# A change to a kernel

A Trainium2 kernel in raw Bass. Each change is traced through the code before it is run; then its result is given, and at the end why.

## The inputs

From the reference program:

~~~python
D_MODEL = 1024
BATCH = 1
SEQ = 256
DEPTH = 2
GRID_W = 64
CTX_LEN = 256
EPS = 1e-6
ROPE_BASE = 10000.0
QBLOCK = 128
N_MOD = 6
MLA_HEADS = 4
MLA_Q_RANK = 256
MLA_KV_RANK = 128
MLA_NOPE = 64
MLA_ROPE = 32
MLA_V = 64
MLA_SCALE = (MLA_NOPE + MLA_ROPE) ** -0.5
SWA_HEADS = 4
SWA_KV_HEADS = 2
SWA_HEAD_DIM = 64
SWA_WINDOW = 128
SWA_SCALE = SWA_HEAD_DIM ** -0.5
DIFF_HEADS = 4
DIFF_QK = 32
DIFF_V = 64
DIFF_SCALE = DIFF_QK ** -0.5
POOL_WINDOWS = (2, 4, 8, 16)
POOL_GROUP = 64
MIX_A = MLA_HEADS * MLA_V
MIX_B = SWA_HEADS * SWA_HEAD_DIM
MIX_C = DIFF_HEADS * DIFF_V
MIX_D = len(POOL_WINDOWS) * POOL_GROUP
D_MIX = MIX_A + MIX_B + MIX_C + MIX_D
IN_SIZES = (MLA_Q_RANK, MLA_KV_RANK, MLA_ROPE,
            SWA_HEADS * SWA_HEAD_DIM, SWA_KV_HEADS * SWA_HEAD_DIM, SWA_KV_HEADS * SWA_HEAD_DIM,
            2 * DIFF_HEADS * DIFF_QK, 2 * DIFF_HEADS * DIFF_QK, DIFF_HEADS * DIFF_V,
            MIX_D)
D_IN = sum(IN_SIZES)
N_EXPERT_GROUPS = 4
D_EXPERT = 512
def setup_inputs(seed: int = 0) -> dict:
    key = jax.random.key(seed)
    ks = jax.random.split(key, 24)
    f32 = jnp.float32
    def nrm(k, shape, scale):
        return jax.random.normal(k, shape, f32) * scale
    return {
        "x": nrm(ks[0], (BATCH, SEQ, D_MODEL), 1.0),
        "c": nrm(ks[1], (BATCH, D_MODEL), 1.0),
        "ctx": nrm(ks[2], (BATCH, CTX_LEN, D_MODEL), 1.0),
        "c_ctx": nrm(ks[3], (D_MODEL,), 1.0),
        "ada_w": nrm(ks[4], (DEPTH, D_MODEL, N_MOD * D_MODEL), 0.5 * D_MODEL ** -0.5),
        "ada_b": nrm(ks[5], (DEPTH, N_MOD * D_MODEL), 0.02),
        "norm_g": 1.0 + nrm(ks[6], (DEPTH, 4, D_MODEL), 0.05),
        "w_in": nrm(ks[7], (DEPTH, D_MODEL, D_IN), D_MODEL ** -0.5),
        "mla_q_gain": 1.0 + nrm(ks[8], (DEPTH, MLA_Q_RANK), 0.05),
        "mla_kv_gain": 1.0 + nrm(ks[9], (DEPTH, MLA_KV_RANK), 0.05),
        "mla_w_uq": nrm(ks[10], (DEPTH, MLA_Q_RANK, MLA_HEADS * (MLA_NOPE + MLA_ROPE)), MLA_Q_RANK ** -0.5),
        "mla_w_ukv": nrm(ks[11], (DEPTH, MLA_KV_RANK, MLA_HEADS * (MLA_NOPE + MLA_V)), MLA_KV_RANK ** -0.5),
        "swa_sink": nrm(ks[12], (DEPTH, SWA_HEADS), 0.5),
        "diff_lambda": nrm(ks[13], (DEPTH, 4, DIFF_QK), 0.1),
        "diff_subln": 1.0 + nrm(ks[14], (DEPTH, DIFF_V), 0.05),
        "pool_w": nrm(ks[15], (DEPTH, len(POOL_WINDOWS), POOL_GROUP, POOL_GROUP), POOL_GROUP ** -0.5),
        "pool_scale": 1.0 + nrm(ks[16], (DEPTH, MIX_D), 0.1),
        "w_out": nrm(ks[17], (DEPTH, D_MIX, D_MODEL), D_MIX ** -0.5),
        "router_gw": nrm(ks[18], (DEPTH, D_MODEL, N_EXPERT_GROUPS), D_MODEL ** -0.5),
        "router_gb": nrm(ks[19], (DEPTH, N_EXPERT_GROUPS), 0.01),
        "router_ew": nrm(ks[20], (DEPTH, D_MODEL, N_EXPERTS), D_MODEL ** -0.5),
        "router_eb": nrm(ks[21], (DEPTH, N_EXPERTS), 0.01),
        "exp_w_gu": nrm(ks[22], (DEPTH, N_EXPERTS, D_MODEL, 2 * D_EXPERT), D_MODEL ** -0.5),
        "exp_w_down": nrm(ks[23], (DEPTH, N_EXPERTS, D_EXPERT, D_MODEL), D_EXPERT ** -0.5),
    }
def setup_inputs(seed=0):
    import zlib
    import numpy as np
    out = dict(_drawn_inputs(seed))
    spreads = {}
    factors = {'mla_kv_gain': 8.0,
     'swa_sink': 64.0,
     'router_gb': 3.499,
     'diff_subln': 5.161,
     'router_eb': 5.585}
    for name, (base, spread) in spreads.items():
        noise = np.random.default_rng([zlib.crc32(name.encode()), seed]).standard_normal(out[name].shape)
        drawn = base * np.exp(spread * noise) if base else spread * noise
        out[name] = jnp.asarray(drawn.astype(out[name].dtype))
    for name, factor in factors.items():
        out[name] = (out[name] * factor).astype(out[name].dtype)
    return out
~~~

## The kernel

This version passes the check below. Parts that the changes do not touch are left out, as marked.

~~~python
import concourse.bass as bass
from concourse import mybir
from contextlib import ExitStack
import numpy as np
F32 = mybir.dt.float32
BF16 = mybir.dt.bfloat16
I32 = mybir.dt.int32
ALU = mybir.AluOpType
ACT = mybir.ActivationFunctionType
AX = mybir.AxisListType
ds = bass.ds
P = 128
D = 1024
KD = D // P
SEQ = 256
NTOK = 512
DEPTH = 2
GRID_W = 64
EPS = 1e-6
HEADS = 4
MLA_NOPE, MLA_ROPE, MLA_V = 64, 32, 64
MLA_QK = MLA_NOPE + MLA_ROPE
MLA_SCALE = MLA_QK ** -0.5
SWA_D, SWA_WINDOW = 64, 128
SWA_SCALE = SWA_D ** -0.5
DIFF_QK = 32
# ... lines 27 to 33 stand in the diff
C_CQ, C_CKV, C_KR, C_BQ, C_BK, C_BV, C_DQ, C_DK, C_DV, C_U, C_END = (
# ... lines 35 to 92 left out
    def sem(self, name):
        if name not in self.sems:
            self.sems[name] = self.ctx.enter_context(self.nc.semaphore(name))
        return self.sems[name]
    def mark(self, family, *keys, by=1):
        self.count[family] = self.count.get(family, 0) + by
        for key in keys:
            assert key not in self.where, key
            self.where[key] = (family, self.count[family])
        return self.sem(family), by
    def name(self, family, key):
        self.where[key] = (family, self.count[family])
    def at(self, *key):
        if self.known is None:
            return self.sem("unknown"), 1
        family, n = self.known.where[key]
        return self.sem(family), n
# ... lines 110 to 116 left out
def hybrid_block(nc, A, out, known=None):
    ctx = ExitStack()
    with ctx:
        M = Marks(nc, ctx, known)
        mark, at, sem = M.mark, M.at, M.sem
        def sb(name, shape, dt=F32):
            return ctx.enter_context(nc.sbuf_tensor(name, shape, dt))
# ... lines 124 to 136 stand in the diff
        rows = R1[:, :].rearrange("p (t d) -> p t d", t=4)
        oT = R1[:, :].rearrange("p (k t) -> p k t", k=KD)
        mixT = hT
# ... lines 140 to 174 stand in the diff
        pa = sb("pa", [P, 2, PADW])
# ... lines 176 to 185 left out
        w_pool = sb("w_pool", [P, 2, P])
# ... lines 187 to 211 left out
        spos = sb("spos", [P, 2, 4], I32)
# ... lines 213 to 221 stand in the diff
        RING, B_SUM, B_ADA = 6, 6, 7
        def C(name, rows_=P):
            a, b = CST[name]
            return cst[0:rows_, a:b]
        ident = C("ident")
# ... lines 227 to 234 left out
        def units(L):
            return [(kind, qt, h) for kind in KINDS for qt in range(q_tokens(L) // P) for h in range(HEADS)]
        TILES = {"cq0": (0, 0), "cq1": (P, 0), "ckv": (C_CKV, 1), "kr": (C_KR, 1), "bk": (C_BK - C_BQ, 1), "bq0": (0, 0),
# ... lines 238 to 250 stand in the diff
        for i in range(4):
# ... lines 252 to 254 left out
        n_stage0 = len(items)
        items += [("in", 1, i) for i in range(4)] + [("out", 1, i) for i in range(2)]
        item_no = {it: n for n, it in enumerate(items)}
        def stage_source(it):
            kind, L, i = it
            if kind == "ada":
                r, kk = i // 4, i % 4
                return A["ada_w"][L].rearrange("(p k) n -> p k n", k=KD)[:, 2 * kk:2 * kk + 2, r * 2048:(r + 1) * 2048]
            if kind == "in":
# ... lines 264 to 272 stand in the diff
            return b[:, 0:KD * n].rearrange("p (k n) -> p k n", k=KD)
# ... lines 274 to 277 left out
        def _(pe):
# ... lines 279 to 352 left out
            def rotate(S, L, name, x, kind, lo, hi):
# ... lines 354 to 356 left out
                nc.tensor.matmul(t[lo:hi, 0:SEQ], r[lo:hi, lo:hi], x, start=True, stop=True)\
                    .then_inc(*mark(S, ("filled", "rot", L, name)))
# ... lines 359 to 365 stand in the diff
                for h in range(HEADS):
                    t = take("qa", L, h)
# ... lines 368 to 377 left out
                for j in range(2):
                    t = take("va", L, j)
                    for i in range(2):
                        tt = 2 * j + i
                        mm = nc.tensor.matmul(t[:, i * 256:(i + 1) * 256], ckv[:, tt * P:(tt + 1) * P], wv,
# ... lines 383 to 389 stand in the diff
                U, nq = units(L), q_tokens(L)
                ada, done = ada_plan(L), 0
                def scores(u):
                    kind, qt, h = U[u]
                    nk = NTOK if qt < 2 else SEQ
                    keys, qs = slice(NTOK - nk, NTOK), slice(qt * P, (qt + 1) * P)
                    if kind == "mla":
                        if qt == 0:
                            pe.wait_ge(*at("roped", L, f"qa{h}"))
# ... lines 399 to 405 stand in the diff
                            pe.wait_ge(*at("roped", L, "bq1"))
# ... lines 407 to 415 stand in the diff
                        if qt == 0 and h == 0:
                            pe.wait_ge(*at("dq_split", L, 1))
                            pe.wait_ge(*at("roped", L, "dk1"))
# ... lines 419 to 425 stand in the diff
# ... lines 426 to 430 left out
                def values(u):
                    kind, qt, h = U[u]
                    n, k0 = (4, 0) if qt < 2 else (2, 2)
                    pe.wait_ge(*at("probT", L, u))
                    if qt == 0 and h == 0:
# ... lines 436 to 443 stand in the diff
# ... lines 444 to 466 left out
                if ada:
                    ada_turn(S, 1, 2)
# ... lines 469 to 475 stand in the diff
                S, nq = f"pe_out{L}", q_tokens(L)
                pe.wait_ge(*at("mixT", L))
                for m in range(KD):
                    it = ("out", L, m // 4)
# ... lines 480 to 512 left out
                        mm = nc.tensor.matmul(t[:, tt * 16:tt * 16 + 16], C("before") if i == tt else ones[:, :],
                                              r16[:, 2, i, :], start=(i == 0), stop=(i == last))
                mm.then_inc(*mark(S, ("filled", "rk", L)))
            def experts(L):
# ... lines 517 to 563 stand in the diff
# ... lines 564 to 609 left out
        def _(act):
# ... lines 611 to 644 left out
            def copy(S, dst, job, n=NTOK, lo=0, hi=P, scale=1.0, keys=()):
                src = read(act, *job)[lo:hi, 0:n]
                a(dst, src, ACT.Copy, scale=scale).then_inc(*mark(S, ("read", *job), *keys))
            def project(L):
# ... lines 649 to 651 left out
                for j in range(2):
                    act.wait_ge(*at("read", f"cq{j}", L))
# ... lines 654 to 671 stand in the diff
                        act.wait_ge(*at("pads"))
                    else:
                        act.wait_ge(*at("dg", L - 1, j))
                    src = read(act, f"u{j}", L)
                    ns = nq // SEQ
                    a(up[j][:, 0:ns, 16:16 + SEQ], src[:, 0:nq].rearrange("p (s t) -> p s t", s=ns), ACT.Copy)\
                        .then_inc(*mark(S, ("read", f"u{j}", L)))
# ... lines 679 to 689 stand in the diff
                U, nq = units(L), q_tokens(L)
# ... lines 691 to 760 left out
# ... lines 761 to 784 stand in the diff
                    act.wait_ge(*at("y_sum", L, tt))
                    if tt == 0:
                        act.wait_ge(*at("tab", L))
# ... lines 788 to 846 left out
        def _(v):
# ... lines 848 to 859 left out
            def ada_columns(S, L, r):
# ... lines 861 to 871 left out
                elif r == 1:
                    tt_(amp[L][:, 1, :, :], mod[L][:, 16:24, :], gains(1), ALU.mult).then_inc(*mark(S, ("amp", L, 1)))
                else:
                    tt_(amp[L][:, 3, :, :], mod[L][:, 40:48, :], gains(3), ALU.mult)
# ... lines 876 to 882 stand in the diff
                tt_(rope_s[i][lo:hi, :], t, C("sin_" + kind)[lo:hi, :], ALU.mult).then_inc(*mark(S, ("read", "rot", L, name)))
                v.wait_ge(*at("read", "rot", L, name))
                v.wait_ge(*at("x_cos", L, name))
                tt_(x, rope_c[i][lo:hi, :], rope_s[i][lo:hi, :], ALU.add).then_inc(*mark(S, ("roped", L, name)))
            def latents(L):
# ... lines 888 to 893 left out
                stt(ckv, ckv, vecT[:, 68 + L:69 + L], rstd[:, :], ALU.mult, ALU.mult).then_inc(*mark(S, ("ckvn", L)))
# ... lines 895 to 908 stand in the diff
                U, nq = units(L), q_tokens(L)
                per = len(U) // 3
                ada = ada_plan(L)
# ... lines 912 to 997 left out
            def route(L):
                S, nt = f"v_route{L}", q_tokens(L) // P
                n = [0]
                def step(ins, *keys):
                    n[0] += 1
                    ins.then_inc(*mark(S, ("step", L, n[0]), *keys))
                    v.wait_ge(*at("step", L, n[0]))
# ... lines 1005 to 1058 left out
                step(nc.vector.tensor_copy(tabs[L][:, T_TOTAL:T_TOTAL + 1], e16[:, 2, 15:16]), ("tab", L))
# ... lines 1060 to 1062 left out
                for which in range(2):
                    step(tt_(r16[:, 4, 0:nt, :], r16[:, 3, 0:nt, :], r16[:, which, 0:nt, :], ALU.mult))
                    step(red(s1(11 + which), r16[:, 4, 0:nt, :], AX.X, ALU.add))
                    step(nc.vector.tensor_copy(spos[:, which, 0:nt], s1(11 + which)))
# ... lines 1067 to 1087 stand in the diff
                for tt in range(nt):
                    v.wait_ge(*at("y_gathered", L, tt))
                    ts(ya[:, tt, :], ya[:, tt, :], rs[:, 9, tt:tt + 1], None, ALU.mult).then_inc(*mark(S, ("y1", L, tt)))
# ... lines 1091 to 1149 left out
        def _(g_):
            gt = nc.gpsimd.tensor_tensor
            def cosines(L):
# ... lines 1153 to 1159 stand in the diff
                    if n >= 2:
                        g_.wait_ge(*at("roped", L, order[n - 2]))
                    gt(rope_c[n % 2][lo:hi, :], x, C("cos_" + kind)[lo:hi, :], ALU.mult).then_inc(*mark(S, ("x_cos", L, name)))
            def pooling(L, j):
                S, ns = f"g_pool{L}", q_tokens(L) // SEQ
                n = [0]
                def step(ins, *keys):
                    n[0] += 1
                    ins.then_inc(*mark(S, ("pstep", L, j, n[0]), *keys))
                    g_.wait_ge(*at("pstep", L, j, n[0]))
# ... lines 1170 to 1177 left out
                else:
# ... lines 1179 to 1185 stand in the diff
                step(gt(d[:, 0:ns, :], d[:, 0:ns, :], up[j][:, 0:ns, 16:16 + SEQ], ALU.subtract), ("dg", L, j))
            def route(L):
# ... lines 1188 to 1191 left out
                for which in range(2):
                    g_.wait_ge(*at("slot", L, which))
                    for tt in range(nt):
                        g_.indirect_dma_start(slot_tab[L], bass.IndirectOffsetOnAxis(ap=spos_t[:, 2, which * 4 + tt:which * 4 + tt + 1], axis=0),
# ... lines 1196 to 1221 stand in the diff
                    for which, dst in ((0, ya), (1, yb)):
                        g_.indirect_dma_start(dst[:, tt, :], None, y_rows,
                                              bass.IndirectOffsetOnAxis(ap=spos[:, which, tt:tt + 1], axis=0))\
                            .then_inc(*mark(f"dma_y{L}{tt}", *([("y_gathered", L, tt)] if which else []), by=16))
            nc.gpsimd.memset(zero_tab[:, :], 0).then_inc(*mark("g_start", ("zero_tab",)))
            nc.gpsimd.memset(zeros[:, :], 0.0).then_inc(*mark("g_start", ("zeros",)))
# ... lines 1228 to 1234 stand in the diff
            for L in range(DEPTH):
# ... lines 1236 to 1247 left out
        @block.sync
# ... lines 1249 to 1266 stand in the diff
                lo, hi = (0, n_stage0) if L == 0 else (n_stage0, len(items))
                if L:
                    sp.wait_ge(sem(f"y_done{L - 1}"), total)
# ... lines 1270 to 1274 left out
                for n in (hi - 2, hi - 1):
                    sp.wait_ge(*at("used", n))
                expert(L, 1, 1)()
# ... lines 1278 to 1289 stand in the diff
                sp.dma_start(out[0, tt * P:(tt + 1) * P, :], rows[:, tt, :]).then_inc(*mark("dma_out", by=16))
            sp.wait_ge(sem("dma_out"), 32)
# ... lines 1292 to 1312 left out
~~~

## The check

Each version is built for the chip and then run in the instruction-level simulator with its race detector on. The run must end, and the outputs must be finite and agree with the reference within bounds. A version can fail by a data race, a semaphore race, a deadlock, NaN or inf, wrong values, a read of memory that it has not written, or a refusal by the build. The simulator fills memory that was never written with NaN and refuses most reads of bytes that still belong to an earlier tile.

## Change 1, to the kernel above

~~~diff
--- before.py
+++ after.py
@@ -27,7 +27,8 @@
 DIFF_SCALE = DIFF_QK ** -0.5
 N_EXP, N_GRP, PER_GRP, F_EXP = 16, 4, 4, 512
 BLK = 64
-MAXBLK = (2 * NTOK + N_EXP * (BLK - 1)) // BLK + 2
+MAXBLK = (2 * NTOK + N_EXP * (BLK - 1)) // BLK
+COLS = MAXBLK + 3
 LAM_INIT = [0.8 - 0.6 * float(np.exp(-0.3 * L)) for L in range(DEPTH)]
 NEG = -1e30
 LN_EXP = "natural_log_exp_and_others"
@@ -124,13 +125,14 @@
         def scratch(name, shape, dt=F32):
             return nc.dram_tensor(name, shape, dt, kind="Internal").ap()
         h_rows = [scratch(f"h_rows{L}", (NTOK if L == 0 else SEQ, D)) for L in range(DEPTH)]
-        slot_tab = [scratch(f"slot_tab{L}", (BLK * MAXBLK, 1), I32) for L in range(DEPTH)]
-        y_rows = scratch("y_rows", (BLK * (MAXBLK - 1), D))
-        W = [sb(f"weights{i}", [P, 12 * D]) for i in range(2)]
+        slot_tab = [scratch(f"slot_tab{L}", (BLK * COLS, 1), I32) for L in range(DEPTH)]
+        y_rows = scratch("y_rows", (BLK * (MAXBLK + 1), D))
+        EXP_W = 12 * D
+        W = [sb(f"weights{i}", [P, EXP_W]) for i in range(2)]
         w_gu = [W[i][:, 0:8 * D].rearrange("p (k c h n) -> p k h c n", k=KD, c=2, h=2) for i in range(2)]
         w_gu_in = [W[i][:, 0:8 * D].rearrange("p (k n) -> p k n", k=KD) for i in range(2)]
         w_dn = [W[i][:, 8 * D:12 * D].rearrange("p (k n) -> p k n", k=4) for i in range(2)]
-        stage = [W[1][:, i * 4 * D:(i + 1) * 4 * D] for i in range(3)]
+        stages = [[W[1 - L % 2][:, i * 4 * D:(i + 1) * 4 * D] for i in range(3)] for L in range(DEPTH)]
         xT = sb("xT", [P, KD, NTOK])
         hT = sb("hT", [P, KD, NTOK])
         R1 = sb("R1", [P, 4 * D])
@@ -140,35 +142,34 @@
         def part(region, lo, n, s=None, **kw):
             a = region[:, lo:lo + n]
             return a.rearrange(s, **kw) if s else a
-        A0 = W[0]
+        places = {}
         o = 0
-        qa = part(A0, o, 4 * NTOK, "p (h t) -> p h t", h=4); o += 4 * NTOK
-        ka = part(A0, o, 4 * NTOK, "p (h t) -> p h t", h=4); o += 4 * NTOK
-        bq = part(A0, o, 2 * NTOK, "p (h t) -> p h t", h=2); o += 2 * NTOK
-        bk = part(A0, o, NTOK); o += NTOK
-        dq = part(A0, o, 4 * NTOK, "p (j v t) -> p j v t", j=2, v=2); o += 4 * NTOK
-        dk = part(A0, o, 2 * NTOK, "p (h t) -> p h t", h=2); o += 2 * NTOK
-        va = part(A0, o, 4 * 256, "p (t c) -> p t c", t=4); o += 4 * 256
-        bv = part(A0, o, 4 * P, "p (t c) -> p t c", t=4); o += 4 * P
-        dv = part(A0, o, 4 * 256, "p (t c) -> p t c", t=4); o += 4 * 256
-        dg = part(A0, o, 2 * NTOK, "p (j t) -> p j t", j=2); o += 2 * NTOK
-        assert o <= 12 * D
+        for name, n, s, kw in (("qa", 4 * NTOK, "p (h t) -> p h t", dict(h=4)), ("ka", 4 * NTOK, "p (h t) -> p h t", dict(h=4)),
+                               ("bq", 2 * NTOK, "p (h t) -> p h t", dict(h=2)), ("bk", NTOK, None, {}),
+                               ("dq", 4 * NTOK, "p (j v t) -> p j v t", dict(j=2, v=2)),
+                               ("dk", 2 * NTOK, "p (h t) -> p h t", dict(h=2)), ("va", 4 * 256, "p (t c) -> p t c", dict(t=4)),
+                               ("bv", 4 * P, "p (t c) -> p t c", dict(t=4)), ("dv", 4 * 256, "p (t c) -> p t c", dict(t=4)),
+                               ("dg", 2 * NTOK, "p (j t) -> p j t", dict(j=2))):
+            places[name] = [part(W[L % 2], o, n, s, **kw) for L in range(DEPTH)]
+            o += n
+        assert o <= EXP_W
+        qas, kas, bqs, bks, dqs, dks, vas, bvs, dvs, dgs = places.values()
         prob = [part(R1, i * NTOK, NTOK) for i in range(4)]
         probT = [part(R1, (4 + i) * NTOK, NTOK, "p (k q) -> p k q", k=4) for i in range(2)]
         rope_c = [part(R1, 6 * NTOK + i * SEQ, SEQ) for i in range(2)]
         rope_s = [part(R1, 7 * NTOK + i * SEQ, SEQ) for i in range(2)]
-        xg = R1[0:BLK, 0:D]
-        xgT = part(R1, D, KD * BLK, "p (k s) -> p k s", k=KD)
-        silu_g = part(R1, D + 512, 256)
-        act_rows = part(R1, D + 768, 256)
-        actT = part(R1, 2 * D, 256, "p (c s) -> p c s", c=2)
-        y_sb = part(R1, 2 * D + 256, 512)
+        xg_in = [R1[0:BLK, i * D:(i + 1) * D] for i in range(2)]
+        xg = R1[0:BLK, 2 * D:3 * D]
+        xgT = part(R1, 3 * D, KD * BLK, "p (k s) -> p k s", k=KD)
         ya = hT[:, :, :].rearrange("p k t -> p (k t)").rearrange("p (t d) -> p t d", t=4)
         yb = rows
         lat = sb("lat", [P, 4 * NTOK])
         cq = part(lat, 0, 2 * NTOK, "p (j t) -> p j t", j=2)
         ckv = part(lat, 2 * NTOK, NTOK)
         kr = part(lat, 3 * NTOK, NTOK)
+        y_sb = [part(lat, i * 512, 512) for i in range(2)]
+        silu_g, act_rows = (part(lat, 1024 + i * 256, 256) for i in range(2))
+        actT = part(lat, 1536, 256, "p (c s) -> p c s", c=2)
         om = [part(lat, i * 4 * 256, 4 * 256, "p (q c) -> p q c", q=4) for i in range(2)]
         PADW = 288
         up = [sb(f"up{j}", [P, 2, PADW]) for j in range(2)]
@@ -213,9 +214,9 @@
         spos_t = sb("spos_t", [P, 3, 8], I32)
         zeros = sb("zeros", [P, D // 2])
         tok_id = sb("tok_id", [P, 4], I32)
-        zero_tab = sb("zero_tab", [BLK, MAXBLK], I32)
-        slots = sb("slots", [BLK, MAXBLK], I32)
-        slot_col = sb("slot_col", [BLK, 1], I32)
+        zero_tab = sb("zero_tab", [BLK, COLS], I32)
+        slots = sb("slots", [BLK, COLS], I32)
+        slot_col = sb("slot_col", [BLK, 2], I32)
         tabs = [sb(f"tab{L}", [P, 64], I32) for L in range(DEPTH)]
         T_NB, T_START, T_CUM, T_TOTAL = 0, 16, 32, 48
         psum = ctx.enter_context(nc.psum_tensor("psum", [P, 8, 512], F32))
@@ -238,13 +239,14 @@
                  "bq1": (0, 0), "dq0": (0, 0), "dq1": (P, 0), "dk0": (C_DK - C_DQ, 1), "dk1": (C_DK - C_DQ + P, 1),
                  "u0": (C_U - C_DV, 0), "u1": (C_U - C_DV + P, 0)}
         VALUES = {"bv": (P, range(4)), "dv0": (256, range(2)), "dv1": (256, range(2, 4))}
-        ROPES = {"kr": (kr[64:96, 0:SEQ], "mla", 64, 96), "bk": (bk[:, 0:SEQ], "swa", 0, P)}
-        for j in range(2):
-            ROPES[f"bq{j}"] = (bq[:, j, 0:SEQ], "swa", 0, P)
-            ROPES[f"dq{j}"] = (dq[:, j, 0, 0:SEQ], "diff", 0, P)
-            ROPES[f"dk{j}"] = (dk[:, j, 0:SEQ], "diff", 0, P)
-        for h in range(HEADS):
-            ROPES[f"qa{h}"] = (qa[0:MLA_QK, h, 0:SEQ], "mla", 0, MLA_QK)
+        ROPES = [{"kr": (kr[64:96, 0:SEQ], "mla", 64, 96), "bk": (bks[L][:, 0:SEQ], "swa", 0, P)} for L in range(DEPTH)]
+        for L in range(DEPTH):
+            for j in range(2):
+                ROPES[L][f"bq{j}"] = (bqs[L][:, j, 0:SEQ], "swa", 0, P)
+                ROPES[L][f"dq{j}"] = (dqs[L][:, j, 0, 0:SEQ], "diff", 0, P)
+                ROPES[L][f"dk{j}"] = (dks[L][:, j, 0:SEQ], "diff", 0, P)
+            for i in range(HEADS):
+                ROPES[L][f"qa{i}"] = (qas[L][0:MLA_QK, i, 0:SEQ], "mla", 0, MLA_QK)
         items = []
         for i in range(4):
             items.append(("ada", 0, i))
@@ -264,9 +266,11 @@
                 a, b = IN_CHUNKS[i]
                 return A["w_in"][L].rearrange("(k p) n -> p k n", p=P)[:, :, a:b]
             return A["w_out"][L].rearrange("(k p) n -> p k n", p=P)[:, :, i * 512:(i + 1) * 512]
+        def stage_buffer(n):
+            return stages[0][n % 3] if n < n_stage0 else stages[1][(n - n_stage0) % 3]
         def staged(it):
             kind, L, i = it
-            b = stage[item_no[it] % 3]
+            b = stage_buffer(item_no[it])
             if kind == "ada":
                 return b.rearrange("p (k g n) -> p k g n", k=2, g=4)
             n = IN_CHUNKS[i][1] - IN_CHUNKS[i][0] if kind == "in" else 512
@@ -359,7 +363,7 @@
             def latent_projections(L):
                 S, nq = f"pe_lat{L}", q_tokens(L)
                 for name in ("kr", "bk", "bq0", "bq1"):
-                    x, kind, lo, hi = ROPES[name]
+                    x, kind, lo, hi = ROPES[L][name]
                     rotate(S, L, name, x, kind, lo, hi)
                 pe.wait_ge(*at("small_w", L))
                 pe.wait_ge(*at("cqn", L))
@@ -383,7 +387,7 @@
                                               start=True, stop=True)
                     mm.then_inc(*mark(S, ("filled", "va", L, j)))
                 for name in ("qa0", "qa1", "qa2", "qa3", "dq0", "dk0", "dq1", "dk1"):
-                    x, kind, lo, hi = ROPES[name]
+                    x, kind, lo, hi = ROPES[L][name]
                     rotate(S, L, name, x, kind, lo, hi)
             def mix(L):
                 S = f"pe_mix{L}"
@@ -399,7 +403,7 @@
                             pe.wait_ge(*at("ka", L, h))
                             pe.wait_ge(*at("kr_out", L, h))
                         t = take("s", L, u, 0)
-                        nc.tensor.matmul(t[:, 0:nk], qa[0:MLA_QK, h, qs], ka[0:MLA_QK, h, keys], start=True, stop=True)\
+                        nc.tensor.matmul(t[:, 0:nk], qas[L][0:MLA_QK, h, qs], kas[L][0:MLA_QK, h, keys], start=True, stop=True)\
                             .then_inc(*mark(S, ("filled", "s", L, u, 0)))
                     elif kind == "swa":
                         if qt == 0 and h == 0:
@@ -407,9 +411,9 @@
                         t = take("s", L, u, 0)
                         lo, local = 64 * (h // 2), qt < 2
                         if local:
-                            nc.tensor.matmul(t[:, 0:SEQ], bq[lo:lo + 64, h % 2, qs], bk[lo:lo + 64, 0:SEQ], start=True, stop=False)
+                            nc.tensor.matmul(t[:, 0:SEQ], bqs[L][lo:lo + 64, h % 2, qs], bks[L][lo:lo + 64, 0:SEQ], start=True, stop=False)
                             nc.tensor.matmul(t[:, 0:SEQ], ident16[:, :], band[:, qt * SEQ:(qt + 1) * SEQ], start=False, stop=True)
-                        mm = nc.tensor.matmul(t[:, nk - SEQ:nk], bq[lo:lo + 64, h % 2, qs], bk[lo:lo + 64, SEQ:NTOK],
+                        mm = nc.tensor.matmul(t[:, nk - SEQ:nk], bqs[L][lo:lo + 64, h % 2, qs], bks[L][lo:lo + 64, SEQ:NTOK],
                                               start=True, stop=True)
                         mm.then_inc(*mark(S, ("filled", "s", L, u, 0)))
                     else:
@@ -419,7 +423,7 @@
                         j, lo = h // 2, 64 * (h % 2)
                         for v in range(2):
                             t = take("s", L, u, v)
-                            nc.tensor.matmul(t[:, 0:nk], dq[lo:lo + 64, j, v, qs], dk[lo:lo + 64, j, keys],
+                            nc.tensor.matmul(t[:, 0:nk], dqs[L][lo:lo + 64, j, v, qs], dks[L][lo:lo + 64, j, keys],
                                              start=True, stop=True).then_inc(*mark(S, ("filled", "s", L, u, v)))
                 def turn(u):
                     kind, qt, h = U[u]
@@ -436,8 +440,8 @@
                         pe.wait_ge(*at("v", L, kind))
                     t = take("o", L, u)
                     for i in range(n):
-                        v = {"mla": va[:, k0 + i, h * 64:h * 64 + 64], "diff": dv[:, k0 + i, h * 64:h * 64 + 64],
-                             "swa": bv[:, k0 + i, (h // 2) * 64:(h // 2) * 64 + 64]}[kind]
+                        v = {"mla": vas[L][:, k0 + i, h * 64:h * 64 + 64], "diff": dvs[L][:, k0 + i, h * 64:h * 64 + 64],
+                             "swa": bvs[L][:, k0 + i, (h // 2) * 64:(h // 2) * 64 + 64]}[kind]
                         mm = nc.tensor.matmul(t[:, 0:64], probT[u % 2][:, i, :], v, start=(i == 0), stop=(i == n - 1))
                     mm.then_inc(*mark(S, ("filled", "o", L, u)))
                 def merge(kind):
@@ -469,7 +473,7 @@
                 for j in range(2):
                     pe.wait_ge(*at("dg", L, j))
                     t = take("pool", L, j)
-                    nc.tensor.matmul(t[:, 0:nq], w_pool[:, j, :], dg[:, j, 0:nq], start=True, stop=True)\
+                    nc.tensor.matmul(t[:, 0:nq], w_pool[:, j, :], dgs[L][:, j, 0:nq], start=True, stop=True)\
                         .then_inc(*mark(S, ("filled", "pool", L, j)))
                 merge("diff")
             def project_out(L):
@@ -517,47 +521,66 @@
                 for job in M.order[-RING:]:
                     pe.wait_ge(*at("read", *job))
                 xt_ps, gu_ps, at_ps, y_ps = (psum[:, b, :] for b in range(4))
-                gathered, x_turned, x_ready = sem(f"gathered{L}"), sem(f"x_turned{L}"), sem(f"x_ready{L}")
+                x_rows, x_turned, x_ready = sem(f"x_rows{L}"), sem(f"x_turned{L}"), sem(f"x_ready{L}")
                 gu_done, act_ready = sem(f"gu_done{L}"), sem(f"act_ready{L}")
                 act_turned, actT_ready, y_done = sem(f"act_turned{L}"), sem(f"actT_ready{L}"), sem(f"y_done{L}")
-                def turn_x():
+                def turn_x(g):
+                    pe.wait_ge(x_rows, g + 1)
+                    pe.sem_inc(sem("pe_hold"), 1)
                     for k in range(KD):
                         mm = nc.tensor.transpose(xt_ps[:, k * BLK:(k + 1) * BLK], xg[:, k * P:(k + 1) * P], ident[0:BLK, 0:BLK])
                     mm.then_inc(x_turned, 1)
+                def gate_up(g, place):
+                    pe.wait_ge(x_ready, g + 1)
+                    for k in range(KD):
+                        for j in range(2):
+                            mm = nc.tensor.matmul(gu_ps[64 * j:64 * j + 64, :], xgT[:, k, :], w_gu[place][:, k, j, :, :],
+                                                  start=(k == 0), stop=(k == KD - 1), skip_group_check=True)
+                    mm.then_inc(gu_done, 1)
+                def turn_act(g):
+                    pe.wait_ge(act_ready, g + 1)
+                    for c in range(2):
+                        mm = nc.tensor.transpose(at_ps[:, c * P:(c + 1) * P], act_rows[:, c * P:(c + 1) * P], ident)
+                    mm.then_inc(act_turned, 1)
+                def down(g, place):
+                    pe.wait_ge(actT_ready, g + 1)
+                    for kk in range(4):
+                        for j in range(2):
+                            mm = nc.tensor.matmul(y_ps[64 * j:64 * j + 64, :],
+                                                  actT[:, kk % 2, (kk // 2) * 64:(kk // 2) * 64 + 64],
+                                                  w_dn[place][:, kk, j * 512:(j + 1) * 512],
+                                                  start=(kk == 0), stop=(kk == 3), skip_group_check=True)
+                    mm.then_inc(y_done, 1)
+                turn_x(0)
                 pe.wait_ge(*at("tab", L))
-                pe.wait_ge(gathered, 16)
-                turn_x()
                 with pe.Fori(0, N_EXP // 2) as pair:
                     for par in range(2):
-                        nb = pe.value_load(tabs[L][0:1, ds(pair * 2 + (T_NB + par), 1)], min_val=1, max_val=8)
-                        g0 = pe.value_load(tabs[L][0:1, ds(pair * 2 + (T_START + par), 1)], min_val=0, max_val=MAXBLK - 1)
-                        landed = (pair + (1 + L * (N_EXP // 2))) * 16
-                        for name in ("w_gu_lo", "w_gu_hi", "w_dn"):
-                            pe.wait_ge(sem(f"{name}{par}"), landed)
+                        place = (par + L) % 2
+                        n_blocks = pe.value_load(tabs[L][0:1, ds(pair * 2 + (T_NB + par), 1)], min_val=1, max_val=8)
+                        start = pe.value_load(tabs[L][0:1, ds(pair * 2 + (T_START + par), 1)], min_val=0, max_val=MAXBLK)
+                        pe.wait_ge(sem(f"w_gu{place}"), (pair + (L * (N_EXP // 2) + 1)) * 32)
                         pe.sem_inc(sem("pe_hold"), 1)
-                        with pe.Fori(0, nb) as b:
-                            g = g0 + b
-                            pe.wait_ge(x_ready, g + 1)
-                            for k in range(KD):
-                                for j in range(2):
-                                    mm = nc.tensor.matmul(gu_ps[64 * j:64 * j + 64, :], xgT[:, k, :], w_gu[par][:, k, j, :, :],
-                                                          start=(k == 0), stop=(k == KD - 1), skip_group_check=True)
-                            mm.then_inc(gu_done, 1)
-                            pe.wait_ge(gathered, (g + 2) * 16)
-                            pe.sem_inc(sem("pe_hold"), 1)
-                            turn_x()
-                            pe.wait_ge(act_ready, g + 1)
-                            for c in range(2):
-                                mm = nc.tensor.transpose(at_ps[:, c * P:(c + 1) * P], act_rows[:, c * P:(c + 1) * P], ident)
-                            mm.then_inc(act_turned, 1)
-                            pe.wait_ge(actT_ready, g + 1)
-                            for kk in range(4):
-                                for j in range(2):
-                                    mm = nc.tensor.matmul(y_ps[64 * j:64 * j + 64, :],
-                                                          actT[:, kk % 2, (kk // 2) * 64:(kk // 2) * 64 + 64],
-                                                          w_dn[par][:, kk, j * 512:(j + 1) * 512],
-                                                          start=(kk == 0), stop=(kk == 3), skip_group_check=True)
-                            mm.then_inc(y_done, 1)
+                        gate_up(start, place)
+                        turn_x(start + 1)
+                        if par:
+                            down(start - 1, 1 - place)
+                        else:
+                            with pe.If(pair > 0):
+                                down(start - 1, 1 - place)
+                        turn_act(start)
+                        pe.wait_ge(sem(f"w_dn{place}"), (pair + (L * (N_EXP // 2) + 1)) * 16)
+                        pe.sem_inc(sem("pe_hold"), 1)
+                        with pe.If(n_blocks > 1):
+                            with pe.Fori(start + 1, start + n_blocks) as g:
+                                gate_up(g, place)
+                                turn_x(g + 1)
+                                down(g - 1, place)
+                                turn_act(g)
+                total = pe.value_load(tabs[L][0:1, T_TOTAL:T_TOTAL + 1], min_val=N_EXP, max_val=MAXBLK)
+                down(total - 1, 1 - L % 2)
+                pe.wait_ge(y_done, total)
+                for s in (gu_done, x_turned, act_turned, y_done):
+                    pe.sem_inc(s, 1)
             def combine(L):
                 S, nt = f"pe_comb{L}", q_tokens(L) // P
                 pe.wait_ge(*at("banks_out", L))
@@ -654,18 +677,18 @@
                     square(S, ("cq", L), j, cq[:, j, 0:nq], nq, j)
                 copy(S, ckv, ("ckv", L))
                 copy(S, kr[64:96, :], ("kr", L), lo=64, hi=96, keys=[("tile", L, "kr")])
-                copy(S, bk, ("bk", L), keys=[("tile", L, "bk")])
+                copy(S, bks[L], ("bk", L), keys=[("tile", L, "bk")])
                 finish_rstd(S, ("cq", L), 1, nq, 256, ("xn", L, 1, KD - 1))
                 square(S, ("ckv", L), 0, ckv, NTOK, 0)
-                copy(S, bv[:, :, :].rearrange("p t c -> p (t c)"), ("bv", L), keys=[("v", L, "swa")])
+                copy(S, bvs[L][:, :, :].rearrange("p t c -> p (t c)"), ("bv", L), keys=[("v", L, "swa")])
                 for j in range(2):
-                    copy(S, bq[:, j, 0:nq], (f"bq{j}", L), nq, scale=SWA_SCALE, keys=[("tile", L, f"bq{j}")])
+                    copy(S, bqs[L][:, j, 0:nq], (f"bq{j}", L), nq, scale=SWA_SCALE, keys=[("tile", L, f"bq{j}")])
                 finish_rstd(S, ("ckv", L), 0, NTOK, 128, ("cqn", L))
                 for j in range(2):
-                    copy(S, dq[:, j, 0, 0:nq], (f"dq{j}", L), nq, scale=DIFF_SCALE, keys=[("tile", L, f"dq{j}")])
-                    copy(S, dk[:, j, :], (f"dk{j}", L), keys=[("tile", L, f"dk{j}")])
+                    copy(S, dqs[L][:, j, 0, 0:nq], (f"dq{j}", L), nq, scale=DIFF_SCALE, keys=[("tile", L, f"dq{j}")])
+                    copy(S, dks[L][:, j, :], (f"dk{j}", L), keys=[("tile", L, f"dk{j}")])
                 for j in range(2):
-                    copy(S, dv[:, 2 * j:2 * j + 2, :].rearrange("p t c -> p (t c)"), (f"dv{j}", L),
+                    copy(S, dvs[L][:, 2 * j:2 * j + 2, :].rearrange("p t c -> p (t c)"), (f"dv{j}", L),
                          keys=[("v", L, "diff")] if j else [])
                 for j in range(2):
                     if L == 0:
@@ -679,11 +702,11 @@
             def latent_projections(L):
                 S, nq = f"act_lat{L}", q_tokens(L)
                 for h in range(HEADS):
-                    copy(S, qa[0:MLA_QK, h, 0:nq], ("qa", L, h), nq, hi=MLA_QK, scale=MLA_SCALE, keys=[("tile", L, f"qa{h}")])
+                    copy(S, qas[L][0:MLA_QK, h, 0:nq], ("qa", L, h), nq, hi=MLA_QK, scale=MLA_SCALE, keys=[("tile", L, f"qa{h}")])
                 for h in range(HEADS):
-                    copy(S, ka[0:MLA_NOPE, h, :], ("ka", L, h), hi=MLA_NOPE, keys=[("ka", L, h)])
+                    copy(S, kas[L][0:MLA_NOPE, h, :], ("ka", L, h), hi=MLA_NOPE, keys=[("ka", L, h)])
                 for j in range(2):
-                    copy(S, va[:, 2 * j:2 * j + 2, :].rearrange("p t c -> p (t c)"), ("va", L, j),
+                    copy(S, vas[L][:, 2 * j:2 * j + 2, :].rearrange("p t c -> p (t c)"), ("va", L, j),
                          keys=[("v", L, "mla")] if j else [])
             def mix(L):
                 S = f"act_mix{L}"
@@ -761,24 +784,39 @@
             def experts(L):
                 gu_done, silu_ready = sem(f"gu_done{L}"), sem(f"silu_ready{L}")
                 act_turned, actT_ready, y_done = sem(f"act_turned{L}"), sem(f"actT_ready{L}"), sem(f"y_done{L}")
-                y_copied, y_stored = sem(f"y_copied{L}"), sem(f"y_stored{L}")
+                y_copied = sem(f"y_copied{L}")
+                def silu(g):
+                    act.wait_ge(gu_done, g + 1)
+                    a(silu_g, psum[:, 1, 0:256], ACT.Silu).then_inc(silu_ready, 1)
+                def actT_out(g):
+                    act.wait_ge(act_turned, g + 1)
+                    a(actT[:, :, :].rearrange("p c s -> p (c s)"), psum[:, 2, 0:256], ACT.Copy).then_inc(actT_ready, 1)
+                def y_out(n, par):
+                    act.wait_ge(y_done, n)
+                    act.wait_ge(sem(f"y_stored{par}{L}"), ((n + 1) >> 1) * 32)
+                    a(y_sb[par], psum[:, 3, :], ACT.Copy).then_inc(y_copied, 1)
+                    act.wait_ge(y_copied, n)
+                    for j in range(2):
+                        act.dma_start(y_rows[ds(n * BLK - BLK, BLK), j * 512:(j + 1) * 512], y_sb[par][64 * j:64 * j + 64, :])\
+                            .then_inc(sem(f"y_stored{par}{L}"), 16)
                 act.wait_ge(*at("tab", L))
                 act.wait_ge(*at("y_zero", 1))
-                act.sem_inc(y_stored, 32)
-                total = act.value_load(tabs[L][0:1, T_TOTAL:T_TOTAL + 1], min_val=N_EXP, max_val=MAXBLK - 1)
-                with act.Fori(0, total) as g:
-                    act.wait_ge(gu_done, g + 1)
-                    a(silu_g, psum[:, 1, 0:256], ACT.Silu).then_inc(silu_ready, 1)
-                    act.wait_ge(act_turned, g + 1)
-                    a(actT[:, :, :].rearrange("p c s -> p (c s)"), psum[:, 2, 0:256], ACT.Copy).then_inc(actT_ready, 1)
-                    act.wait_ge(y_done, g + 1)
-                    act.wait_ge(y_stored, (g + 1) * 32)
-                    a(y_sb, psum[:, 3, :], ACT.Copy).then_inc(y_copied, 1)
-                    act.wait_ge(y_copied, g + 1)
-                    for j in range(2):
-                        act.dma_start(y_rows[ds(g * BLK, BLK), j * 512:(j + 1) * 512], y_sb[64 * j:64 * j + 64, :])\
-                            .then_inc(y_stored, 16)
-                act.wait_ge(y_stored, total * 32 + 32)
+                for par in range(2):
+                    act.sem_inc(sem(f"y_stored{par}{L}"), 32)
+                total = act.value_load(tabs[L][0:1, T_TOTAL:T_TOTAL + 1], min_val=N_EXP, max_val=MAXBLK)
+                silu(0)
+                actT_out(0)
+                silu(1)
+                y_out(1, 0)
+                actT_out(1)
+                with act.Fori(1, (total + 1) >> 1) as pair:
+                    for par in range(2):
+                        g = pair * 2 + par
+                        silu(g)
+                        y_out(g, 1 - par)
+                        actT_out(g)
+                y_out(((total + 1) >> 1) * 2, 1)
+                act.sem_inc(sem("hold_act"), 1)
             def combine(L):
                 S, nt = f"act_comb{L}", q_tokens(L) // P
                 for tt in range(nt):
@@ -876,7 +914,7 @@
                     stt(amp[L][:, 2, :, :], mod[L][:, 32:40, :], 1.0, gains(2), ALU.add, ALU.mult).then_inc(*mark(S, ("amp", L, 2)))
             roped = []
             def rope(S, L, name):
-                x, kind, lo, hi = ROPES[name]
+                x, kind, lo, hi = ROPES[L][name]
                 i = len(roped) % 2
                 roped.append((L, name))
                 t = read(v, "rot", L, name)[lo:hi, 0:SEQ]
@@ -895,14 +933,14 @@
                 rope(S, L, "kr")
                 v.wait_ge(*at("roped", L, "kr"))
                 for h in range(HEADS):
-                    nc.vector.tensor_copy(ka[64:96, h, :], kr[64:96, :]).then_inc(*mark(S, ("kr_out", L, h)))
+                    nc.vector.tensor_copy(kas[L][64:96, h, :], kr[64:96, :]).then_inc(*mark(S, ("kr_out", L, h)))
                 for name in ("bk", "bq0", "bq1", "qa0", "qa1", "qa2", "qa3"):
                     rope(S, L, name)
                 for j in range(2):
                     rope(S, L, f"dq{j}")
                     v.wait_ge(*at("roped", L, f"dq{j}"))
-                    ts(dq[:, j, 1, 0:nq], dq[:, j, 0, 0:nq], C("parity")[:, 1:2], None, ALU.mult).then_inc(*mark(S, ("dq_odd", L, j)))
-                    ts(dq[:, j, 0, 0:nq], dq[:, j, 0, 0:nq], C("parity")[:, 0:1], None, ALU.mult).then_inc(*mark(S, ("dq_split", L, j)))
+                    ts(dqs[L][:, j, 1, 0:nq], dqs[L][:, j, 0, 0:nq], C("parity")[:, 1:2], None, ALU.mult).then_inc(*mark(S, ("dq_odd", L, j)))
+                    ts(dqs[L][:, j, 0, 0:nq], dqs[L][:, j, 0, 0:nq], C("parity")[:, 0:1], None, ALU.mult).then_inc(*mark(S, ("dq_split", L, j)))
                     rope(S, L, f"dk{j}")
             def mix(L):
                 S = f"v_mix{L}"
@@ -1067,21 +1105,23 @@
                     q = spos_t[:, :, which * 4:which * 4 + nt]
                     ts(q[:, 0], spos[:, which, 0:nt], BLK - 1, None, ALU.bitwise_and)
                     step(ts(q[:, 1], spos[:, which, 0:nt], 6, None, ALU.logical_shift_right))
-                    step(stt(q[:, 2], q[:, 0], float(MAXBLK), q[:, 1], ALU.mult, ALU.add), ("slot", L, which))
+                    step(stt(q[:, 2], q[:, 0], float(COLS), q[:, 1], ALU.mult, ALU.add), ("slot", L, which))
             def experts(L):
                 x_turned, x_ready = sem(f"x_turned{L}"), sem(f"x_ready{L}")
                 silu_ready, act_ready = sem(f"silu_ready{L}"), sem(f"act_ready{L}")
                 def x_out():
                     return nc.vector.tensor_copy(xgT[:, :, :].rearrange("p k s -> p (k s)"), psum[:, 0, :]).then_inc(x_ready, 1)
-                total = v.value_load(tabs[L][0:1, T_TOTAL:T_TOTAL + 1], min_val=N_EXP, max_val=MAXBLK - 1)
+                total = v.value_load(tabs[L][0:1, T_TOTAL:T_TOTAL + 1], min_val=N_EXP, max_val=MAXBLK)
                 v.wait_ge(x_turned, 1)
                 x_out()
-                with v.Fori(0, total) as g:
-                    v.wait_ge(silu_ready, g + 1)
-                    tt_(act_rows, silu_g, psum[:, 1, 256:512], ALU.mult).then_inc(act_ready, 1)
-                    v.wait_ge(x_turned, g + 2)
-                    x_out()
-                v.wait_ge(x_ready, total + 1)
+                with v.Fori(0, (total + 1) >> 1) as pair:
+                    for par in range(2):
+                        g = pair * 2 + par
+                        v.wait_ge(silu_ready, g + 1)
+                        tt_(act_rows, silu_g, psum[:, 1, 256:512], ALU.mult).then_inc(act_ready, 1)
+                        v.wait_ge(x_turned, g + 2)
+                        x_out()
+                v.wait_ge(x_ready, ((total + 1) >> 1) * 2 + 1)
                 nc.vector.memset(rs[:, 31, 0:1], 0.0).then_inc(*mark(f"v_comb{L}", ("banks_out", L)))
             def combine(L):
                 S, nt = f"v_comb{L}", q_tokens(L) // P
@@ -1153,7 +1193,7 @@
                 S = f"g_rope{L}"
                 order = ["kr", "bk", "bq0", "bq1", "qa0", "qa1", "qa2", "qa3", "dq0", "dk0", "dq1", "dk1"]
                 for n, name in enumerate(order):
-                    x, kind, lo, hi = ROPES[name]
+                    x, kind, lo, hi = ROPES[L][name]
                     g_.wait_ge(*at("tile", L, name))
                     if n:
                         g_.wait_ge(*at("x_cos", L, order[n - 1]))
@@ -1179,7 +1219,7 @@
                     widen(pb, pa, 2, PADW - 2, 1)
                     widen(pa, pb, 4, PADW - 4, 2)
                     widen(pb, pa, 8, PADW - 8, 4, 64)
-                d = dg[:, j, :].rearrange("p (s t) -> p s t", s=2)
+                d = dgs[L][:, j, :].rearrange("p (s t) -> p s t", s=2)
                 for r, src in ((0, pa), (64, pb)):
                     for s in range(ns):
                         step(gt(d[r:r + 64, s, :], src[r:r + 64, s, 16:16 + SEQ], inv_count[r:r + 64, j, :], ALU.mult))
@@ -1196,26 +1236,40 @@
                                               tok_id[:, tt:tt + 1], None)\
                             .then_inc(*mark(f"dma_slot{L}", ("slots_out", L, which, tt), by=16))
                 g_.wait_ge(*at("slots_out", L, 1, nt - 1))
-                g_.dma_start(slots[:, :], slot_tab[L].rearrange("(s b) o -> s (b o)", b=MAXBLK)).then_inc(*mark(f"dma_slots{L}", ("slots", L), by=16))
+                g_.dma_start(slots[:, :], slot_tab[L].rearrange("(s b) o -> s (b o)", b=COLS)).then_inc(*mark(f"dma_slots{L}", ("slots", L), by=16))
             def experts(L):
-                gathered, x_turned, col_ready = sem(f"gathered{L}"), sem(f"x_turned{L}"), sem(f"col_ready{L}")
+                x_rows, x_turned, col_ready = sem(f"x_rows{L}"), sem(f"x_turned{L}"), sem(f"col_ready{L}")
                 g_.wait_ge(*at("slots", L))
                 g_.wait_ge(*at("h_stored", L, q_tokens(L) // P - 1))
-                nc.gpsimd.tensor_copy(slot_col[:, :], slots[:, 0:1]).then_inc(col_ready, 1)
-                g_.wait_ge(col_ready, 1)
-                def gather():
-                    g_.indirect_dma_start(xg, None, h_rows[L], bass.IndirectOffsetOnAxis(ap=slot_col[:, 0:1], axis=0))\
-                        .then_inc(gathered, 16)
-                gather()
-                g_.wait_ge(*at("tab", L))
-                total = g_.value_load(tabs[L][0:1, T_TOTAL:T_TOTAL + 1], min_val=N_EXP, max_val=MAXBLK - 1)
-                with g_.Fori(1, total + 1) as g:
-                    g_.wait_ge(x_turned, g)
-                    nc.gpsimd.tensor_copy(slot_col[:, :], slots[:, ds(g, 1)]).then_inc(col_ready, 1)
+                def gather(g, par):
+                    nc.gpsimd.tensor_copy(slot_col[:, par:par + 1], slots[:, ds(g, 1)]).then_inc(col_ready, 1)
                     g_.wait_ge(col_ready, g + 1)
                     g_.sem_inc(sem("hold"), 1)
-                    gather()
-                g_.wait_ge(sem(f"y_stored{L}"), total * 32 + 32)
+                    g_.indirect_dma_start(xg_in[par], None, h_rows[L], bass.IndirectOffsetOnAxis(ap=slot_col[:, par:par + 1], axis=0))\
+                        .then_inc(sem(f"gathered{par}{L}"), 16)
+                def pass_on(g, par):
+                    g_.wait_ge(sem(f"gathered{par}{L}"), ((g >> 1) + 1) * 16)
+                    if not isinstance(g, int) or g:
+                        g_.wait_ge(x_turned, g)
+                    g_.sem_inc(sem("hold"), 1)
+                    nc.gpsimd.tensor_copy(xg, xg_in[par]).then_inc(x_rows, 1)
+                    g_.wait_ge(x_rows, g + 1)
+                for par in range(2):
+                    gather(par, par)
+                g_.wait_ge(*at("tab", L))
+                total = g_.value_load(tabs[L][0:1, T_TOTAL:T_TOTAL + 1], min_val=N_EXP, max_val=MAXBLK)
+                pairs = (total >> 1) + 1
+                for par in range(2):
+                    pass_on(par, par)
+                    gather(par + 2, par)
+                with g_.Fori(1, pairs - 1) as pair:
+                    for par in range(2):
+                        pass_on(pair * 2 + par, par)
+                        gather(pair * 2 + (par + 2), par)
+                pass_on(pairs * 2 - 2, 0)
+                pass_on(pairs * 2 - 1, 1)
+                for par in range(2):
+                    g_.wait_ge(sem(f"y_stored{par}{L}"), ((total + 1) >> 1) * 32 + 32)
                 g_.sem_inc(sem("hold"), 1)
                 g_.wait_ge(*at("banks_out", L))
                 for tt in range(q_tokens(L) // P):
@@ -1228,7 +1282,7 @@
             nc.gpsimd.iota(tok_id[:, :], [[P, 4]], base=0, channel_multiplier=1).then_inc(*mark("g_start", ("tok_id",)))
             g_.wait_ge(*at("zero_tab"))
             for L in range(DEPTH):
-                g_.dma_start(slot_tab[L].rearrange("(s b) o -> s (b o)", b=MAXBLK), zero_tab[:, :])\
+                g_.dma_start(slot_tab[L].rearrange("(s b) o -> s (b o)", b=COLS), zero_tab[:, :])\
                     .then_inc(*mark("dma_zero", ("slots_zero", L), by=16))
             g_.wait_ge(*at("tok_id"))
             g_.wait_ge(*at("const"))
@@ -1249,18 +1303,19 @@
         def _(sp):
             def load(n):
                 it = items[n]
-                if n >= 3 and not (n >= n_stage0 and n - 3 < n_stage0):
+                if n >= (3 if n < n_stage0 else n_stage0 + 3):
                     sp.wait_ge(*at("used", n - 3))
-                sp.dma_start(staged(it) if it[0] != "ada" else stage[n % 3].rearrange("p (k c) -> p k c", k=2), stage_source(it))\
+                sp.dma_start(staged(it) if it[0] != "ada" else stage_buffer(n).rearrange("p (k c) -> p k c", k=2), stage_source(it))\
                     .then_inc(*mark(f"dma_stage{n % 3}", ("staged", n), by=16))
             def expert(L, e, par):
                 gu = A["exp_w_gu"][L].rearrange("e (k p) n -> e p k n", p=P)
                 dn = A["exp_w_down"][L].rearrange("e (k p) n -> e p k n", p=P)
                 def pick(x):
                     return x[e] if isinstance(e, int) else x[ds(e, 1), :, :, :].squeeze(0)
-                for i, name in enumerate(("w_gu_lo", "w_gu_hi")):
-                    sp.dma_start(w_gu_in[par][:, 4 * i:4 * i + 4, :], pick(gu)[:, 4 * i:4 * i + 4, :]).then_inc(sem(f"{name}{par}"), 16)
-                return lambda: sp.dma_start(w_dn[par], pick(dn)).then_inc(sem(f"w_dn{par}"), 16)
+                place = (par + L) % 2
+                for i in range(2):
+                    sp.dma_start(w_gu_in[place][:, 4 * i:4 * i + 4, :], pick(gu)[:, 4 * i:4 * i + 4, :]).then_inc(sem(f"w_gu{place}"), 16)
+                return lambda: sp.dma_start(w_dn[place], pick(dn)).then_inc(sem(f"w_dn{place}"), 16)
             sp.dma_start(rows[:, 0:2, :], A["x"][0].rearrange("(t p) d -> p t d", p=P)).then_inc(*mark("dma_x", by=16))
             sp.dma_start(rows[:, 2:4, :], A["ctx"][0].rearrange("(t p) d -> p t d", p=P)).then_inc(*mark("dma_x", ("x_rows",), by=16))
             for L in range(DEPTH):
@@ -1278,12 +1333,12 @@
                 sp.wait_ge(*at("tab", L))
                 with sp.Fori(1, N_EXP // 2) as pair:
                     for par in range(2):
-                        cum = sp.value_load(tabs[L][0:1, ds(pair * 2 + (T_CUM - 2 + par), 1)], min_val=1, max_val=MAXBLK - 1)
+                        cum = sp.value_load(tabs[L][0:1, ds(pair * 2 + (T_CUM - 2 + par), 1)], min_val=1, max_val=MAXBLK)
                         sp.wait_ge(sem(f"gu_done{L}"), cum)
                         down = expert(L, pair * 2 + par, par)
                         sp.wait_ge(sem(f"y_done{L}"), cum)
                         down()
-                total = sp.value_load(tabs[L][0:1, T_TOTAL:T_TOTAL + 1], min_val=N_EXP, max_val=MAXBLK - 1)
+                total = sp.value_load(tabs[L][0:1, T_TOTAL:T_TOTAL + 1], min_val=N_EXP, max_val=MAXBLK)
             for tt in range(2):
                 for half in range(2):
                     sp.wait_ge(*at("read", "fin", tt, half))
~~~

### Trace

1. Hunks in order.
   - `MAXBLK` loses its `+ 2`. `COLS = MAXBLK + 3`.
   - `slot_tab` is resized; `y_rows` is written with the new `MAXBLK`. `stages` and the attention buffers become per-layer, in alternating halves of `W`.
   - Expert scratch is re-placed: `xg_in[0..1]`, `xg` and `xgT` in `R1`; `y_sb[0..1]`, `silu_g`, `act_rows` and `actT` in `lat`.
   - `zero_tab`, `slots` and `slot_col` are widened. `ROPES` becomes per-layer, and `stage_buffer(n)` is new.
   - PE experts are pipelined: `down` trails by one block. Semaphores are `x_rows`, `w_gu{place}`, `w_dn{place}`, plus closing `sem_inc`s.
   - ACT experts use two `y_sb` and `y_stored{par}{L}`. DVE experts run in pairs, with stride `COLS` in the slot formula.
   - Pool experts have two gathers in flight and copy into `xg`.
   - SP changes its stage waits, `place` and `max_val`.

2. Sizes. `MAXBLK` = (1024 + 16·63)//64 = 2032//64 = 31 and `COLS` = 34. Sixteen experts with at least one block each and 1024 assignments need at most 31 blocks, so `max_val=MAXBLK` holds. `y_rows` has 64·32 = 2048 rows, as before (64·(33−1)). Slot address `q0*34 + q1` matches the view `b=COLS` in both the zeroing and the read-back. SBUF growth is 4 + 4 + 4 bytes, before any padding. In `R1`, `xgT` ends at 3072 + 512 = 3584, under 4096. In `lat`, `actT` ends at 1536 + 256 = 1792, under 2048.

3. Halves of `W`. L=0 has attention in W[0] and stages in W[1]; L=1 has attention in W[1] and stages in W[0]. `place = (par + L) % 2` puts expert 0 in the attention half and expert 1 in the stage half in both layers. Does the first L=1 stage load overwrite live weights? SP waits `y_done0 >= total` first. All downs are then complete, and matmuls complete in program order, as the Trainium skill's TensorE page states. The L=1 attention writes to W[1] come after staged weights reach PE, so after the same wait. Closed. Lines 1270 to 1274, with the expert 0 preload, are left out.

4. Stage ring. For n ≥ `n_stage0`, the buffer is `(n - n_stage0) % 3`. Item n reuses the buffer of n−3 and waits `used` n−3 from `n_stage0 + 3` on. The first three follow the `y_done0` wait. The semaphore `dma_stage{n % 3}` need not share the buffer's index; it is still the same for n and n−3. Closed.

5. PE order for block g is gate_up(g), turn_x(g+1), down(g−1), turn_act(g). Block 0 skips down through `pe.If(pair > 0)`.
   - Bank 0: turn_x(g+1) follows the wait `x_ready >= g+1`, so DVE has copied block g out.
   - Bank 1: gate_up(g) follows turn_act(g−1), which waited `act_ready >= g`. DVE's multiply and the silu before it are done.
   - Bank 2: turn_act(g) follows down(g−1), which waited `actT_ready >= g`.
   - Bank 3: down(g−1) needs actT_out(g−1), issued by ACT after y_out(g−1) waited `y_copied >= g−1`. Block g−2 has been read.
   No bank is shared unordered.

6. SBUF scratch.
   - `actT`: actT_out(g) follows y_out(g), which waited `y_done >= g`, so down(g−1) has read it. The prologue order silu(0), actT_out(0), silu(1), y_out(1,0), actT_out(1) agrees.
   - `silu_g` and `act_rows`: silu(g) waits `gu_done >= g+1`. That gate_up follows turn_act(g−1), so both old readers are finished.
   - `xgT`: x_out for g+1 follows `silu_ready >= g+1`, so gate_up(g) is done.

7. Pool. gather 0 and 1, then pass_on(0), gather(2), pass_on(1), gather(3). `col_ready` runs 1, 2, 3, 4, matching `g + 1`. gather(2,0) reuses `xg_in[0]` and `slot_col` column 0 after `gathered0 >= 16` and `x_rows >= 1`. pass_on(2) waits for 32. Each parity has one gather in flight, so no count is filled by another DMA. pass_on(g) overwrites `xg` after `x_turned >= g`, when turn_x(g−1) has finished.

8. Last trips, total = 16. `pairs` = 9, with gathers and passes 0..17. pass_on(17) waits `x_turned >= 17`, and turn_x(0..16) gives 17. DVE runs 8 pairs: its last waits are silu 16 and `x_turned` 17, then `x_ready` 17. ACT ends with y_out(16, 1). The closing PE increments are not needed.

9. Total = 31. `pairs` = 16, passes 0..31. turn_x(31) needs `x_rows` 32, which exists. DVE goes to g = 31 and waits `silu_ready` 32 and `x_turned` 33; turns give 32 and the closing `sem_inc` one more. silu(31) needs `gu_done` 32 = 31 + 1. actT_out(31) needs 31 + 1 and y_out(32, 1) needs `y_done` 31 + 1. The phantom reads use already written banks. Its store takes rows 1984 to 2047, inside `y_rows`. `x_ready` ends at 1 + 32 = 33 = 16·2 + 1. The `sem_inc`s follow `pe.wait_ge(y_done, total)`, so they cannot precede the real increments.

10. Do the `y_stored` counts agree? y_out(n) always uses buffer (n−1)%2. With initial 32: n=1 and n=2 wait 32, n=3 waits 64 = 32 + two stores of 16. The final Pool wait `((total+1)>>1)*32 + 32` gives 288 for total 16 and 544 for 31, equal to 8 and 16 stores per buffer plus 32. No hang.

11. Weights. Each `w_gu{place}` gains 32 per expert, eight experts a layer; at L=1, pair 0 the wait is 288 = 256 + 32. SP reloads after `gu_done >= cum` of expert e−2, so PE's earlier wait has passed. `w_dn` is reloaded after `y_done >= cum`. For dn(e), that needs the last down of e−2, which PE runs in expert e−1 before waiting `w_dn` of e−1. PE meets `w_dn(e)` only later, in expert e. No cycle. The last `down(total - 1, 1 - L % 2)` names expert 15's place in both layers.

12. Removed wait: ACT's final wait on `y_stored`. May L=1 overwrite `y_sb` in `lat` while stores read it? Pool waits both counts before gathering. DVE waits `y_gathered`, and ACT's combine waits `y_sum`; ACT reaches the next projection after that. Closed.

13. Start of experts. `xg_in[1]` and the new `xg`, `xgT` cover tiles 1 to 3 of `rows`. The first gather waits the last `h_stored`, the copies come later, and tile 3 is that last tile at L=0. Whether that count covers every tile rests on left-out marks. `lat`'s old `om` data is consumed by PE long before `h_stored`. At the end, `yb` gathers into `rows` follow `banks_out`, which waits the last `x_ready`; pass_on has waited every gather.

14. Forecast. No fault is found. The riskiest access is the padded block on an odd total, closed by PE's increments after `pe.wait_ge(y_done, total)`. The next is the reuse of `xg`, closed by `g_.wait_ge(x_turned, g)`. The remaining risk is in left-out lines and in the nested loops with loaded bounds. A pass is expected.

Verdict before the run: it passes the check (chance of passing: 83 in 100).

### Result

The version failed with a data race.

~~~text
RaceCondition: Single-core race (core 0)
WRITE(R1) without proper synchronization with prior op WRITE(R1) which is DVE instruction #488, but this WRITE is only synchronized with DVE instructions through #487.
Prior Instruction I-5585 : DVE TensorCopy wait:S[x_turned0]>=R[DVE_tmp_5582] out=[dt.float32@R1_set+3072:[[4096, 128], [1, 512]]] in=[dt.float32@psum_set:[[4096, 128], [1, 512]]]  update:S[x_ready0]++1
Current Instruction I-5591 : DVE TensorCopy wait:S[x_turned0]>=R[DVE_tmp_5588] out=[dt.float32@R1_set+3072:[[4096, 128], [1, 512]]] in=[dt.float32@psum_set:[[4096, 128], [1, 512]]]  update:S[x_ready0]++1
~~~

## Trying a fix

The message names two DVE `x_out` copies into `xgT` (R1 offset 3072) at layer 0. The prior write is DVE #488, I-5585; the later, I-5591, knows DVE only through #487. This fits the two `par` bodies on an odd `total`. At g = total−1, #487 is the `act_rows` multiply, covered by PE's `act_ready` wait, and #488 raises `x_ready` to total+1. At padded g = total, the copy waits `x_turned >= total+2`. Ordinarily `gate_up` waits on `x_ready` before the next `turn_x`. The last increment instead comes from the new closing `pe.sem_inc(s, 1)`, behind `y_done` alone; `silu_ready` and `gu_done` trace back to the same place. A repair must make PE wait for `x_ready >= total+1` before that loop. Placed there, it also covers every closing increment; the `silu_g`, `act_rows` and `actT` writes already have such waits.

~~~diff
--- before.py
+++ after.py
@@ -579,4 +579,5 @@
                 total = pe.value_load(tabs[L][0:1, T_TOTAL:T_TOTAL + 1], min_val=N_EXP, max_val=MAXBLK)
                 down(total - 1, 1 - L % 2)
+                pe.wait_ge(x_ready, total + 1)
                 pe.wait_ge(y_done, total)
                 for s in (gu_done, x_turned, act_turned, y_done):
~~~

The padded copy can now start only after PE has seen the preceding copy's `x_ready` increment. No cycle arises: that copy needs `x_turned >= total+1`, given by `turn_x(total)`, and `silu_ready >= total`, both reached before the closing loop. For even totals the same count is the last one, so the wait also ends. What weighs against it is code after this point, including layer 1 and left-out combine lines, that the race kept from running. Chance of passing: 84 in 100.

The patched version passed the check.

The run confirms that the new `x_ready` wait removes the reported race and that no other fault shows on this input; the patched version was not run on a chip. The wait supplies the missing order, so it cures the race. On an even total no padded copy follows, and the wait only holds back increments that nothing needs. All parts of the change remain. Two phrases of the try are too strong. A repair need not make PE wait: DVE could itself wait for `x_ready >= g + 1` before the `x_out()` in its loop (not run). Nor did the closing increment stand behind `y_done` alone: PE's earlier waits come before it too, but the highest of them on `x_ready` is for total, one short of the count needed.

## Why change 1 failed

The rule comes from the message: DVE's program order alone does not order its two writes. Before the change, `v.Fori(0, total)` took each `x_turned` from a real `turn_x()`.

The Trainium skill's VectorE page says that the drain is not a data-visibility fence. Yet both copies take the same unchanged bank 0, and nothing multiplies by `xgT` in between, so likely only the checker objects (not run).

The trace in hindsight. Step 9 went wrong. It took the padded trip and found "turns give 32 and the closing `sem_inc` one more", which is the count DVE needs. It then cleared the increments because they "follow `pe.wait_ge(y_done, total)`". The count shows that the wait is met and the `y_done` line that the increments come last, but neither shows which earlier DVE write the signal covers.

Step 6 tested `xgT` only against its reader, `gate_up(g)`, and never against DVE's own previous write. Step 14 is false where it finds no fault: it named the padded block as the riskiest access and called it closed by the same `y_done` line.

Listing PE's waits before `for s in (gu_done, x_turned, act_turned, y_done):` and comparing the last `x_ready` count with the one that the previous copy raises would have shown the gap; the patched version closes it at that place.

Step 10's wording also slips: 288 and 544 need 16 and 32 DMAs of 16 per buffer, or 8 and 16 calls of `y_out`; its sums are right.

To carry over. Where a loop is padded and plain semaphore increments stand in for the missing work, check for each access that they release that some wait or explicit drain orders it after every earlier conflicting access of the same bytes, including, off TensorE, the receiving engine's own last write. The wait may stand before the increment or in the engine that receives it.
